# A change to a kernel

A Trainium2 kernel in Tile. Each change is traced through the code before it is run; then its result is given, and at the end why.

## The inputs

From the reference program:

~~~python
D_MODEL = 2048
BATCH = 1
SEQ = 256
DEPTH = 1
POOL_WIDTH = D_MODEL // 4
POOL_WINDOWS = (2, 4, 8, 16)
N_POOL_GROUPS = len(POOL_WINDOWS)
POOL_GROUP = POOL_WIDTH // N_POOL_GROUPS
RWKV_WIDTH = D_MODEL - POOL_WIDTH
HEAD_SIZE = 64
N_RWKV_HEADS = RWKV_WIDTH // HEAD_SIZE
DECAY_LORA = 64
AAA_LORA = 64
GATE_LORA = 224
RWKV_IN = 3 * RWKV_WIDTH + DECAY_LORA + AAA_LORA + GATE_LORA
IN_WIDTH = POOL_WIDTH + RWKV_IN
D_FF = 5632
MACARON_WEIGHT = 0.5
N_SUBLAYERS = 3
N_MOD = 3
NORM_EPS = 1e-6
LN_X_EPS = 1e-5 * HEAD_SIZE
kernel_name = 'hybrid_pool_rwkv7_macaron_block'
_drawn_inputs = setup_inputs
def setup_inputs(seed: int = 0) -> dict:
    key = jax.random.key(seed)
    ks = jax.random.split(key, 32)
    f32 = jnp.float32
    L, D = DEPTH, D_MODEL
    def nrm(k, shape, scale):
        return jax.random.normal(k, shape, f32) * scale
    return {
        'x': nrm(ks[0], (BATCH, SEQ, D), 1.0),
        'c': nrm(ks[1], (BATCH, D), 1.0),
        'w_ada': nrm(ks[2], (L, D, N_SUBLAYERS * N_MOD * D), 0.1 * D ** -0.5),
        'b_ada': nrm(ks[3], (L, N_SUBLAYERS * N_MOD * D), 0.02),
        'norm_pre': 1.0 + nrm(ks[4], (L, N_SUBLAYERS, D), 0.05),
        'norm_post': 1.0 + nrm(ks[5], (L, N_SUBLAYERS, D), 0.05),
        'ffn1_w_gate': nrm(ks[6], (L, D, D_FF), D ** -0.5),
        'ffn1_w_up': nrm(ks[7], (L, D, D_FF), D ** -0.5),
        'ffn1_w_down': nrm(ks[8], (L, D_FF, D), D_FF ** -0.5),
        'w_in': nrm(ks[9], (L, D, IN_WIDTH), D ** -0.5),
        'mu_shift': jax.random.uniform(ks[10], (L, RWKV_IN), f32, 0.0, 1.0),
        'pool_w': nrm(ks[11], (L, N_POOL_GROUPS, POOL_GROUP, POOL_GROUP), POOL_GROUP ** -0.5),
        'pool_scale': 1.0 + nrm(ks[12], (L, POOL_WIDTH), 0.1),
        'w0': jax.random.uniform(ks[13], (L, RWKV_WIDTH), f32, -6.0, 1.0),
        'w2': nrm(ks[14], (L, DECAY_LORA, RWKV_WIDTH), 0.1 * DECAY_LORA ** -0.5),
        'a0': nrm(ks[15], (L, RWKV_WIDTH), 0.1),
        'a2': nrm(ks[16], (L, AAA_LORA, RWKV_WIDTH), 0.5 * AAA_LORA ** -0.5),
        'g2': nrm(ks[17], (L, GATE_LORA, RWKV_WIDTH), GATE_LORA ** -0.5),
        'k_k': 0.85 + nrm(ks[18], (L, RWKV_WIDTH), 0.05),
        'k_a': 1.0 + nrm(ks[19], (L, RWKV_WIDTH), 0.05),
        'r_k': nrm(ks[20], (L, N_RWKV_HEADS, HEAD_SIZE), 0.1),
        'lnx_w': 1.0 + nrm(ks[21], (L, RWKV_WIDTH), 0.05),
        'lnx_b': nrm(ks[22], (L, RWKV_WIDTH), 0.02),
        'w_out': nrm(ks[23], (L, D, D), D ** -0.5),
        'ffn2_w_gate': nrm(ks[24], (L, D, D_FF), D ** -0.5),
        'ffn2_w_up': nrm(ks[25], (L, D, D_FF), D ** -0.5),
        'ffn2_w_down': nrm(ks[26], (L, D_FF, D), D_FF ** -0.5),
    }
def setup_inputs(seed=0):
    import zlib
    import numpy as np
    out = dict(_drawn_inputs(seed))
    spreads = {}
    factors = {'w2': 8.0, 'k_k': 2.977, 'lnx_b': 5.743}
    for name, (base, spread) in spreads.items():
        noise = np.random.default_rng([zlib.crc32(name.encode()), seed]).standard_normal(out[name].shape)
        drawn = base * np.exp(spread * noise) if base else spread * noise
        out[name] = jnp.asarray(drawn.astype(out[name].dtype))
    for name, factor in factors.items():
        out[name] = (out[name] * factor).astype(out[name].dtype)
    return out
~~~

## The kernel

This version passes the check below. Parts that the changes do not touch are left out, as marked.

~~~python
from contextlib import ExitStack, nullcontext
import numpy as np
import concourse.bacc as bacc
import concourse.bass as bass
import concourse.tile as tile
from concourse import mybir
from concourse.bass_utils import run_bass_kernel_spmd
F32 = mybir.dt.float32
F32R = mybir.dt.float32r
AF = mybir.ActivationFunctionType
ALU = mybir.AluOpType
PSUM = bass.MemoryType.PSUM
P = 128
T = 256
D = 2048
KD = D // P
# ... lines 17 to 21 left out
MERGE = 4
# ... lines 23 to 30 left out
R = 1536
NP = R // P
RWKV_IN = 3 * R + 64 + 64 + 224
C = 64
NC = T // C
# ... lines 36 to 41 left out
def constant_pack():
    p, f = np.arange(P)[:, None], np.arange(P)[None, :]
    q, j = p % C, np.arange(C)[None, :]
    same = (p // C == f // C).astype(np.float32)
# ... lines 46 to 50 left out
    parts = {
# ... lines 52 to 65 left out
class Block:
    def __init__(self, ctx, tc, I, out):
        self.ctx, self.tc, self.nc, self.I, self.out = ctx, tc, tc.nc, I, out
# ... lines 69 to 81 left out
    def tile(self, pool, shape, dt=F32, tag=None, **kw):
        return pool.tile(shape, dt, tag=tag, name=self.name(tag), **kw)
    def constants(self):
        nc, const = self.nc, self.const
        width = sum(w for _, w in CONST_LAYOUT)
        ct = self.tile(const, [P, width], tag="consts")
        nc.sync.dma_start(ct[:, :P + 32], self.I["consts"][:, :P + 32])
        self.consts = ct
        at = 0
# ... lines 91 to 93 left out
        self.ones = self.tile(const, [P, P], tag="ones")
# ... lines 95 to 99 left out
    def load_columns(self, groups, psum):
# ... lines 101 to 115 left out
        for items, used in sets:
            st = self.work()[:, 0, :P]
# ... lines 118 to 120 left out
            ps = self.tile(psum, [P, 512], tag="mm")[:, :P]
# ... lines 122 to 137 left out
        for off, take, ct, at in self.col[key]:
# ... lines 139 to 142 left out
        for off, take, ct, at in self.col[key]:
# ... lines 144 to 146 left out
    def load(self, w, kt0, nkt, c0, nc_, tag="raw", bufs=None):
        raw = self.tile(self.raws, [P, nkt, nc_], tag=tag, **({"bufs": bufs} if bufs else {}))
        self.nc.sync.dma_start(
            raw, w[kt0 * P:(kt0 + nkt) * P, c0:c0 + nc_].rearrange("(k p) c -> p k c", p=P))
        return raw
    def split(self, raw, into=None):
        nc = self.nc
        shape = list(raw.shape)
        hi, lo = into(shape) if into else [self.tile(self.split_pool, shape, F32R, tag=t) for t in ("hi", "lo")]
        with self.tc.high_priority() if self.gates else self.tc.high_priority(self.split_ahead):
            a = nc.scalar.copy(hi, raw)
            d = nc.vector.tensor_tensor(lo, raw, hi.bitcast(F32), ALU.subtract)
        if self.gates:
            for op, gate in zip((a, d), self.gates.pop(0)):
                self.after(op, gate, "urgency")
        return hi, lo
    def mm3(self, ps, hi, lo, x, start, stop):
        nc = self.nc
# ... lines 165 to 170 stand in the diff
            if len(vs) == 1:
                tasks += [[(vs[0], c0, 512) for c0 in (h * 1024, h * 1024 + 512)] for h in range(2)]
            else:
                for q, (k0, n) in enumerate(FIRST_BLOCKS):
                    tasks.append([(v, k0 * P, n * P) for v in vs])
                    self.ada_end[vs, q] = 4 * len(tasks)
            self.ada_end[vs] = 4 * len(tasks)
        self.ada_tasks = [(cols, k0) for cols in tasks for k0 in range(0, KD, 4)]
        self.ada_pos = 0
        self.mod = self.tile(self.const, [P, 9, KD], tag="mod")
    def ada_step(self, psum):
        nc = self.nc
        if self.ada_pos == len(self.ada_tasks):
            return
        cols, k0 = self.ada_tasks[self.ada_pos]
# ... lines 186 to 192 stand in the diff
        for kk in range(k0, k0 + 4, per):
            raw = self.tile(self.raws, [P, per, 2, width], tag="ada", bufs=self.ada_bufs)
            w = self.I["w_ada"][kk * P:(kk + per) * P, :].rearrange("(k p) c -> p k c", p=P)
            if (v0, c0 + width) == (v1, c1):
                nc.sync.dma_start(raw.rearrange("p k j c -> p k (j c)"), w[:, :, v0 * D + c0:v0 * D + c0 + 2 * width])
            else:
                for j, (v, c, _) in enumerate(cols):
                    nc.sync.dma_start(raw[:, :, j, :], w[:, :, v * D + c:v * D + c + width])
            for i in range(per):
                ck = self.csilu[:, kk + i:kk + i + 1]
                if kk + i == 0:
# ... lines 204 to 209 stand in the diff
            if v0 != v1:
                for i in range(2 * n):
                    nc.tensor.matmul(ps[:, i:i + 1], acc[:, i // n, i % n * P:(i % n + 1) * P], self.ones[:, :1],
                                     start=True, stop=True)
            else:
                flip = self.tile(self.raws, [P, 2 * width], tag="ada", bufs=self.ada_bufs)
                nc.vector.transpose(flip, acc.rearrange("p j c -> p (j c)"))
                sums = self.tile(self.small, [P, 2 * n, 4], tag="sums")
                nc.vector.tensor_reduce(sums.rearrange("p k q -> p (k q)"), flip.rearrange("p (b t) -> p b t", t=32),
                                        mybir.AxisListType.X, ALU.add)
                for q in range(4):
                    nc.tensor.matmul(ps[32 * q:32 * q + 32, :], self.quads, sums[:, :, q], start=True, stop=True)
            for j, (v, c, _) in enumerate(cols):
                for a, m, ap in self.columns("b_ada", v * KD + c // P, n):
                    nc.vector.tensor_tensor(self.mod[:, v, c // P + a:c // P + a + m], ps[:, j * n + a:j * n + a + m],
                                            ap, ALU.add)
    def ada_finish(self, upto, psum):
        while self.ada_pos < self.ada_end[upto]:
            self.ada_step(psum)
# ... lines 229 to 252 left out
        self.ln_exp(out, out, AF.Exp, scale=-0.5)
# ... lines 254 to 257 left out
        return self.tile(self.small, [P, 1], tag="row", bufs=32)
# ... lines 259 to 274 left out
    def pre_rows(self, tt, k0, n):
        cs = slice(k0 * P, (k0 + n) * P)
        return self.nc.scalar.activation(self.y[:, tt, cs], self.x[:, tt, cs], AF.Copy, scale=self.rpre[tt])
    def pre_block(self, s, k0, n, psum, gates=False):
# ... lines 279 to 285 left out
            ps = self.tile(psum, [P, 512], tag="mm").rearrange("p (k t) -> p k t", k=2)
# ... lines 287 to 312 left out
    def post_begin(self, s, weight, more, psum, rows, junk):
        nc = self.nc
        g = self.tile(self.small, [P, KD], tag="gpost")
        for a, n, ap in self.columns("norm_post", s * KD, KD):
            nc.vector.scalar_tensor_tensor(g[:, a:a + n], self.mod[:, 3 * s + 2, a:a + n], 1.0, ap,
                                           ALU.add, ALU.mult)
        if weight != 1.0:
            nc.vector.tensor_scalar(g, g, weight, None, ALU.mult)
        ps = self.tile(psum, [P, 512], tag="mm")
        nc.tensor.transpose(ps[:KD, :P], g, self.ident)
        flat = self.tile(self.small, [KD, P], tag="grow", bufs=1)
        nc.vector.tensor_copy(flat, ps[:KD, :P])
        dram = self.tile(self.dram, [D], tag="g")
        nc.scalar.dma_start(dram.rearrange("(k p) -> k p", p=P), flat)
        for h, row in enumerate(rows):
            nc.scalar.dma_start(row, dram[h * 1024:(h + 1) * 1024].partition_broadcast(P))
        self.post_g, self.junk, self.more = rows, junk, more
        self.stats = self.tile(self.small, [P, 2, 3, 5], tag="stats")
        self.base, self.chain = {}, ([], [])
    def post_rows(self, cb, tt, c0, n, y, total=None):
        nc = self.nc
        cs = slice(cb * 512 + c0, cb * 512 + c0 + n)
# ... lines 335 to 338 left out
        st = lambda i: self.stats[:, tt, i, piece:piece + 1]
# ... lines 340 to 422 left out
    def post_zz(self, tt):
        self.rzz[tt] = self.row()
        return self.nc.vector.tensor_scalar(self.rzz[tt], self.stats[:, tt, 2, 4:5], self.base[tt][:, 2:3], self.rpost[tt],
                                            ALU.add, ALU.mult)
    def post_new(self, tt):
        self.up[tt] = self.row()
        return self.nc.vector.tensor_scalar(self.up[tt], self.rzz[tt], self.xz[tt], self.rpost[tt], ALU.add, ALU.mult)
    def pre_rsqrt(self, tt):
        parts = self.rsqrt_row(self.up[tt], *self.xbias[tt], 1.0 / D)
        self.rpre[tt] = parts[0]
        return parts
    def post_update(self, tt, k0, n):
        cs = slice(k0 * P, (k0 + n) * P)
        x = self.x[:, tt, cs]
        return self.nc.vector.scalar_tensor_tensor(x, self.y[:, tt, cs], self.rpost[tt], x, ALU.mult, ALU.add)
    def rows_mm(self, ps, tt, hi, lo, x, start, stop):
        nc = self.nc
        ts = slice(tt * P, (tt + 1) * P)
# ... lines 441 to 459 stand in the diff
                    held.append(piece)
                    continue
                for b in range(len(parts)):
                    use(b, *piece)
# ... lines 464 to 469 stand in the diff
        nc = self.nc
        for q, (b0, bn) in enumerate(blocks):
            block(b0, bn)
            for i, (w, c0, n, outs, parts) in enumerate(loads):
                k0, kn = b0, bn
                if parts is not None and b0 + bn <= MERGE:
                    if b0 + bn < MERGE:
                        tick(q, i)
                        continue
                    k0, kn = 0, MERGE
                raw = self.load(w, k0, kn, c0, n)
                tick(q, i)
                nk = min(kn, (512 if self.gates else piece) // n)
                row, t0, t1 = outs, 0, KD - 1
                if parts is not None:
                    banks = [outs() for _ in parts]
                    row = [((2 * b + j) * P, bank[:, j, :], j == 0, j == 1) for b, bank in enumerate(banks)
                           for j in range(2)]
                    t0, t1 = k0, k0 + kn - 1
                for pc in range(0, kn, nk):
                    hi, lo = self.split(raw[:, pc:pc + nk, :])
                    for off, ps, first, last in row:
                        for k in range(nk):
                            kt = k0 + pc + k
                            cs = slice(off, off + P)
                            self.mm3(ps, hi[:, k, cs], lo[:, k, cs], self.hT[:, kt],
                                     first and kt == t0, last and kt == t1)
                if parts is not None:
                    for part, bank in zip(parts, banks):
                        if k0 == 0:
# ... lines 500 to 506 stand in the diff
        acts = []
        bank = lambda: self.tile(mm, [P, 2, T], tag="mm")
        pair = lambda dt: self.tile(actp, [P, 2, 2, T], dt, tag="act")
        def tick(more=True):
            nonlocal chunk
            chunk += 1
            if more and int(chunk / every) > int((chunk - 1) / every):
                self.ada_step(mm)
        def act(gate, up, spare=False):
            nonlocal last
            s = self.tile(actp, [P, 2, T], tag="silu", bufs=2)
            last = nc.scalar.activation(s, gate, AF.Silu)
            nc.vector.tensor_tensor(s, s, up, ALU.mult)
            a = self.work_as(F32R) if spare else pair(F32R)
            nc.scalar.copy(a[:, :, 0, :], s)
            nc.vector.tensor_tensor(a[:, :, 1, :], s, a[:, :, 0, :].bitcast(F32), ALU.subtract)
            acts.extend([a[:, 0], a[:, 1]])
# ... lines 524 to 531 left out
        for i in range(0, len(spilled), 2):
            for which, w in enumerate((wg, wu)):
                parts = [a[:, :, which, :] for a in spilled[i:i + 2]]
# ... lines 535 to 541 left out
        for gi, n in enumerate(groups):
            for f in range(f0 if gi else FF_OUTER + spill, f0 + n, 2):
                pss = []
                for w in (wg, wu):
                    ps = bank()
                    pss.append(ps)
                    for kc in range(2):
                        raw = self.load(w, 8 * kc, 8, f * P, 2 * P)
                        tick()
                        for pc in range(2):
                            hi, lo = self.split(raw[:, 4 * pc:4 * pc + 4, :])
                            for c in range(2):
                                for k in range(4):
                                    kt = 8 * kc + 4 * pc + k
                                    cs = slice(c * P, (c + 1) * P)
# ... lines 557 to 560 left out
            if final:
# ... lines 562 to 564 left out
                total = self.tile(actp, [P, 1024], tag="act")
                post_begin(rows, [junk[:, i, :] for i in range(2)])
            for cb in range(4):
                apart = final and cb == 3
                banks = [self.tile(mm, [P, 512], tag="mm") for _ in range(3 if apart else 2)]
                def load(kc):
                    raw = self.load(wd, f0 + 4 * kc, 4, cb * 512, 512)
                    tick(not final)
                    return raw
                def done(tt, c0, n, ps):
                    y = self.y[:, tt, cb * 512 + c0:cb * 512 + c0 + n]
                    if gi == 0:
                        nc.vector.tensor_copy(y, ps)
                    elif final:
                        t = total[:, tt * 512 + c0:tt * 512 + c0 + n]
                        self.post_rows(cb, tt, c0, n, t, lambda: nc.vector.tensor_tensor(t, y, ps, ALU.add))
                    else:
# ... lines 582 to 588 stand in the diff
        self.nc.sync.dma_start(self.x[:, tt, :], self.I["x"][tt * P:(tt + 1) * P, :])
    def store(self, tt):
        for q in range(4):
            self.post_update(tt, 4 * q, 4)
            cs = slice(q * 512, (q + 1) * 512)
            self.nc.sync.dma_start(self.out[tt * P:(tt + 1) * P, cs], self.x[:, tt, cs])
    def shift(self, out, ps, key, i):
        nc = self.nc
        nc.scalar.activation(out, ps, AF.Copy, scale=self.column("1-" + key, i))
        nc.vector.scalar_tensor_tensor(out[:, 1:], ps[:, :T - 1], self.column(key, i), out[:, 1:],
                                       ALU.mult, ALU.add)
    def dense(self, w, c0, n, x, cb):
        ps = self.tile(self.mm, [P, 2, T], tag="mm")
        for kc in range(2):
            raw = self.load(w, 8 * kc, 8, c0, n * P)
            self.tick()
            for pc in range(4):
                hi, lo = self.split(raw[:, 2 * pc:2 * pc + 2, :])
                for c in range(n):
                    for k in range(2):
                        kt = 8 * kc + 2 * pc + k
                        cs = slice(c * P, (c + 1) * P)
# ... lines 611 to 618 left out
    def mixer(self, ctx):
        nc, tc, I = self.nc, self.tc, self.I
        pool = lambda name, bufs, **kw: ctx.enter_context(tc.tile_pool(name=name, bufs=bufs, **kw))
        self.chunks, self.every = 0, ADA_MIXER
        self.mm = pool("mmx", 2, space=PSUM)
        self.pa = pool("pa", 1, space=PSUM)
        self.w1 = pool("w1", 1)
        self.w2p = pool("w2p", 2)
        self.split_pool = pool("splitx", 4)
        self.gp = pool("gp", 3)
        self.work = lambda: self.tile(self.gp, [P, 4, T], tag="G")
        w_in = I["w_in"]
# ... lines 631 to 636 left out
        def lora(i, ps):
            if i == 0:
                self.shift(xa, ps, "mu_shift", 36)
                last.append(nc.scalar.activation(xw[:C, :], xa[:C, :], AF.Tanh))
            else:
                key, j = (("mu_shift", 37), ("mu_tail", 0))[i - 1]
                t = self.tile(self.small, [P, T], tag="t1", bufs=4)
                self.shift(t, ps, key, j)
                last.append(nc.scalar.activation(xg[:, i - 1, :], t, AF.Sigmoid))
# ... lines 646 to 658 stand in the diff
                                     (352 - P, banks[1][:, 0, :], True, True)], None)]
        for which in range(3):
            loads.append((w_in, POOL_WIDTH + which * R, 2 * P,
                          [(i * P, banks[2 + which][:, i, :], i == 0, i == 1) for i in range(2)], None))
        self.outer(BLOCKS, loads, lambda k0, n: self.next_block(1, k0, n, self.mm), lambda q, i: self.tick() if q >= 3 else None, 512)
        for i in range(3):
            lora(i, banks[i // 2][:, i % 2, :])
        self.use_ln_exp(last)
        self.xw, self.xa, self.xg = xw, xa, xg
        for i in range(2):
            for which in range(3):
                take(which, i, banks[2 + which][:, i, :])
        for g in range(NP // 2):
            lw = self.load_lora(g)
            if g:
                for which in range(3):
                    self.dense(w_in, POOL_WIDTH + which * R + g * 2 * P, 2, self.hT,
# ... lines 676 to 683 stand in the diff
            self.dense(w_in, h * 2 * P, 2, self.hT, lambda i, ps: self.pool_branch(2 * h + i, ps))
        for k in range(KD):
            y = self.yT[:, k, :]
            nc.scalar.copy(self.hT[:, k, 0, :], y)
            nc.vector.tensor_tensor(self.hT[:, k, 1, :], y, self.hT[:, k, 0, :].bitcast(F32), ALU.subtract)
        self.ada_finish((5,), self.mm)
        self.every = ADA_OUT
        rows = [self.tile(self.gp, [P, 1024], tag="G") for _ in range(2)]
# ... lines 692 to 710 stand in the diff
        pw = self.tile(self.w2p, [P, P], tag="pool_w", bufs=1)
        nc.sync.dma_start(pw, self.I["pool_w"][i])
        work = self.tile(self.gp, [P, 2, NC, P], tag="G").rearrange("p a c t -> p (a c t)")
        u, *s = [work[:, n * (PAD + T):(n + 1) * (PAD + T)] for n in range(3)]
        for t in [u] + s:
            nc.vector.memset(t[:, :PAD], 0.0)
        nc.scalar.copy(u[:, PAD:], ps)
        cur, step = u, 1
        while step < win:
            nxt = s[0] if cur is not s[0] else s[1]
            nc.vector.tensor_tensor(nxt[:, PAD:], cur[:, PAD:], cur[:, PAD - step:PAD + T - step], ALU.add)
            cur, step = nxt, 2 * step
        pooled = s[0] if cur is not s[0] else s[1]
        head, rest = slice(PAD, PAD + 16), slice(PAD + 16, PAD + T)
# ... lines 725 to 727 left out
        po = self.tile(self.pa, [P, 512], tag="sa")[:, :T]
        nc.tensor.matmul(po, pw, pooled[:, PAD:], start=True, stop=True)
        nc.scalar.activation(self.yT[:, i, :], po, AF.Copy, scale=self.column("pool_scale", i))
    def load_lora(self, g):
        nc, I = self.nc, self.I
        cs = slice(g * 2 * P, (g + 1) * 2 * P)
        w2 = self.tile(self.w2p, [C + 1, 2 * P], tag="lw2")
        a2 = self.tile(self.w2p, [P, 2 * P], tag="la2")
        g2 = self.tile(self.w2p, [P, 2, 2 * P], tag="lg2")
        nc.sync.dma_start(w2[:C, :], I["w2"][:, cs])
        nc.sync.dma_start(w2[C:C + 1, :], I["w0"][cs].rearrange("(n p) -> n p", n=1))
        nc.sync.dma_start(a2[C:, :], I["a2"][:, cs])
        nc.sync.dma_start(g2[:, 0, :], I["g2"][:P, cs])
# ... lines 741 to 747 stand in the diff
        hs = (slice(0, C), slice(C, P))
        t1 = lambda: self.tile(self.small, [P, T], tag="t1", bufs=4)
        sa = lambda: self.tile(self.pa, [P, 512], tag="sa")
        ga = lambda: self.tile(self.pa, [P, 512], tag="ga")
        ch = lambda t: t.rearrange("p (c t) -> p c t", c=NC)
        ps = sa()
        for tt in range(2):
            nc.tensor.matmul(ps[:, tt * P:(tt + 1) * P], self.xw[:, tt * P:(tt + 1) * P], w2[:, cs],
                             start=True, stop=True)
        nc.tensor.matmul(ps[:, T:], a2[C:, cs], self.xa[C:, :], start=True, stop=True)
        e = self.tile(self.w2p, [P, 2 * T], tag="sig", bufs=1)
        self.ln_exp(e[:, :T], ps[:, :T], AF.Exp, scale=-1.0)
        self.ln_exp(e[:, T:], ps[:, T:], AF.Exp, scale=-1.0, bias=self.column("-a0", j))
# ... lines 761 to 766 stand in the diff
        ps = sa()
        L, ns = ps[:, :T], ps[:, T:]
        for tt in range(2):
            nc.tensor.matmul(L[:, tt * P:(tt + 1) * P], sg[:, tt * P:(tt + 1) * P], self.tri, start=True, stop=True)
        nc.tensor.matmul(ns, self.blocks, sq, start=True, stop=True)
        W = self.tile(self.w2p, [P, NC, C + 1], tag="W")
        nc.vector.memset(W[:, :, 0:1], 1.0)
        self.ln_exp(W[:, :, 1:], ch(L), AF.Exp)
        Wi = self.tile(self.w2p, [P, T], tag="Wi", bufs=1)
        self.ln_exp(Wi, L, AF.Exp, scale=-1.0)
        n2, nrm = t1(), t1()
        nc.vector.tensor_scalar(n2, ns, 1e-24, None, ALU.max)
        self.rsqrt(nrm, None, n2, sq, None, None)
        kk = self.tile(self.w2p, [P, T], tag="kk", bufs=1)
        nc.vector.scalar_tensor_tensor(kk, k, k_k, nrm, ALU.mult, ALU.mult)
# ... lines 782 to 818 stand in the diff
        zb = lambda: self.tile(self.pa, [P, 512], tag="zb")
        ch = lambda t: t.rearrange("p (c t) -> p c t", c=NC)
        NB = C // B
        blk = lambda t: t.rearrange("p c (b t) -> p c b t", b=NB)
        bm = self.bmask.unsqueeze(1).unsqueeze(3).broadcast_to([P, NC, NB, B])
        ex = self.tile(self.w2p, [P, NC, NB, B], tag="pm")
        nc.vector.tensor_tensor(ex, blk(T1), bm, ALU.mult)
        comp = self.tile(self.w1, [P, NC, B], tag="comp")
        nc.vector.tensor_reduce(comp, ex.rearrange("p c b t -> p c t b"), mybir.AxisListType.X, ALU.add)
# ... lines 828 to 833 stand in the diff
        x = self.tile(self.w1, [P, NC, B], tag="x")
        nc.vector.tensor_copy(x, self.imask.unsqueeze(1).broadcast_to([P, NC, B]))
        for s_ in range(B - 1):
            n = B - 1 - s_
            tmp = self.tile(self.w1, [P, NC, B], tag="xt")
# ... lines 839 to 844 stand in the diff
        for c, h in units:
            nc.tensor.matmul(ps[hs[h], c], ZX[hs[h], c, 1], self.eye[hs[h]], start=True, stop=True)
# ... lines 847 to 858 stand in the diff
                nc.tensor.matmul(ps[hs[h], c, 1], pm[hs[h], c], ZX[hs[h], c, 1], start=True, stop=True)
            ZX = self.tile(self.w2p, [P, NC, 2, C], tag="ZX")
            if n < 4:
                nc.scalar.copy(ZX, ps)
# ... lines 863 to 868 stand in the diff
        ps = pb()[:, :NC * H].rearrange("p (c t) -> p c t", c=NC)
        for c, h in units:
            nc.tensor.matmul(ps[dn[h], c], T1[up[h], c, H:], ZX[up[h], c, 0, :H], start=True, stop=True)
# ... lines 872 to 900 stand in the diff
        G, ar, X, SV, S0, bt, W = (st[n] for n in ("G", "ar", "X", "SV", "S0", "bt", "W"))
        hs = (slice(0, C), slice(C, P))
        sb = lambda n: self.tile(self.pa, [P, 512], tag="sb")[:, :n]
        t2 = lambda: self.tile(self.w2p, [P, T], tag="t2", bufs=3)
        yp = self.tile(self.pa, [P, 512], tag="y")[:, :T]
        for c in range(NC):
            ps = sb(C)
            for h in range(2):
                q = hs[1 - h] if c == 0 else slice(0, P)
# ... lines 910 to 935 stand in the diff
        nc.tensor.matmul(ps, self.blocks, sq, start=True, stop=True)
        var, inv = t2(), t2()
        self.rsqrt(inv, ps, var, sq, 1.0 / C, LN_EPS)
        nc.vector.scalar_tensor_tensor(inv, yp, self.column("lnx_w", j), inv, ALU.mult, ALU.mult)
        nc.vector.scalar_tensor_tensor(inv, inv, self.column("lnx_b", j), st["bv"], ALU.add, ALU.add)
        ps = sb(T)
# ... lines 942 to 947 stand in the diff
        self.y = self.tile(self.big, [P, 2, D], tag="y")
        self.yT = self.y.rearrange("p t (k c) -> p (t k) c", c=T)
        self.hT = self.tile(self.big, [P, KD, 2, T], F32R, tag="hT")
        self.col = {}
        vec = lambda *names: [(n, I[n]) for n in names]
        self.csilu = self.tile(self.const, [P, KD], tag="csilu")
        nc.scalar.activation(self.csilu[:, :1], self.eps, AF.Silu)
        self.load_columns(vec("c"), mm)
        for a, n, ap in self.columns("c", 0, KD):
# ... lines 957 to 967 left out
        for tt in range(2):
            self.pre_begin(tt)
    def begin_rest(self, mm):
        nc, I = self.nc, self.I
# ... lines 972 to 975 left out
    def phase(self, ctx, raws, split, ada_bufs, split_ahead=0):
# ... lines 977 to 979 left out
        self.raws = ctx.enter_context(tc.tile_pool(name=self.name("raws"), bufs=raws))
        if split:
            self.split_pool = ctx.enter_context(tc.tile_pool(name=self.name("split"), bufs=split))
    def ffn_pools(self, ctx):
        tc = self.tc
        self.phase(ctx, 4, 4, 4)
        work = ctx.enter_context(tc.tile_pool(name=self.name("work"), bufs=2))
        self.work = lambda: self.tile(work, [P, 4, T], tag="work")
        self.work_as = lambda dt: self.tile(work, [P, 2, 2, T], dt, tag="work")
        mm = ctx.enter_context(tc.tile_pool(name=self.name("mm"), bufs=8, space=PSUM))
        return mm, ctx.enter_context(tc.tile_pool(name=self.name("act"), bufs=8))
    def run(self):
        I = self.I
        self.constants()
        with ExitStack() as ph:
            mm, actp = self.ffn_pools(ph)
            self.begin(mm)
            def block(k0, n):
                q = [b[0] for b in FIRST_BLOCKS].index(k0)
                self.ada_finish(((1, 0), q), mm)
                for tt in range(2):
                    self.pre_rows(tt, k0, n)
                self.pre_block(0, k0, n, mm)
            def tick(q, i):
                if q == len(FIRST_BLOCKS) - 1:
                    if i == 0:
                        self.begin_rest(mm)
                elif i in TICKS:
# ... lines 1008 to 1014 stand in the diff
        with ExitStack() as ph:
            mm, actp = self.ffn_pools(ph)
            def block(k0, n):
                self.next_block(2, k0, n, mm)
# ... lines 1019 to 1025 stand in the diff
FLAT = {"c", "b_ada", "norm_pre", "norm_post", "mu_shift", "pool_scale", "w0", "a0", "k_k", "k_a", "r_k",
        "lnx_w", "lnx_b"}
def host_layout(inputs):
    arrays = {}
    for n in NAMES:
        a = np.asarray(inputs[n])[0]
        arrays[n] = np.ascontiguousarray(a.reshape(-1) if n in FLAT else a)
    arrays["consts"] = constant_pack()
    return arrays
def kernel(**inputs):
    arrays = host_layout(inputs)
    nc = bacc.Bacc("TRN2", target_bir_lowering=False, num_devices=1)
    I = {n: nc.dram_tensor(f"in_{n}_dram", a.shape, F32, kind="ExternalInput").ap() for n, a in arrays.items()}
    out = nc.dram_tensor("out_0_dram", (T, D), F32, kind="ExternalOutput").ap()
    with tile.TileContext(nc) as tc, ExitStack() as ctx:
        Block(ctx, tc, I, out).run()
    r = run_bass_kernel_spmd(nc, [{f"in_{n}_dram": a for n, a in arrays.items()}], core_ids=[0])
    return np.asarray(r.results[0]["out_0_dram"]).reshape(1, T, D)
~~~

## The check

Each version is built for the chip and then run in the instruction-level simulator with its race detector on. The run must end, and the outputs must be finite and agree with the reference within bounds. A version can fail by a data race, a semaphore race, a deadlock, NaN or inf, wrong values, a read of memory that it has not written, or a refusal by the build. The simulator fills memory that was never written with NaN and refuses most reads of bytes that still belong to an earlier tile. Tile gives a tile its slot at its first write; tiles of one tag take their slots in the order in which the code first writes them, while other ready work may be reordered; a deadlock over slots is found when the kernel is built.

## Change 1, to the kernel above

~~~diff
--- before.py
+++ after.py
@@ -165,6 +165,10 @@
         nc.tensor.matmul(ps, hi, x[:, 0, :], start=start, stop=False)
         nc.tensor.matmul(ps, hi, x[:, 1, :], start=False, stop=False)
         nc.tensor.matmul(ps, lo, x[:, 0, :], start=False, stop=stop)
+    def warm(self, psum, n):
+        ps = self.tile(psum, [P, 512], tag="mm")
+        for _ in range(n):
+            self.nc.tensor.matmul(ps, self.ones, self.consts[:, :512], start=True, stop=True)
     def ada_begin(self, order):
         tasks, self.ada_end = [], {}
         for vs in order:
@@ -186,7 +190,6 @@
         width = cols[0][2]
         (v0, c0, _), (v1, c1, _) = cols
         per = 512 // width
-        self.ada_pos += 1
         if k0 == 0:
             self.acc = self.tile(self.accs, [P, 2, width], tag="acc")
         acc = self.acc
@@ -204,6 +207,7 @@
                     self.later(nc.vector.tensor_scalar(acc, raw[:, i], ck, None, ALU.mult))
                 else:
                     self.later(nc.vector.scalar_tensor_tensor(acc, raw[:, i], ck, acc, ALU.mult, ALU.add))
+        self.ada_pos += 1
         if k0 == KD - 4:
             n = width // P
             ps = self.tile(psum, [P, 512], tag="mm")[:, :2 * n]
@@ -441,19 +445,26 @@
         nc.tensor.matmul(ps, x[:, 0, ts], hi, start=start, stop=False)
         nc.tensor.matmul(ps, x[:, 0, ts], lo, start=False, stop=False)
         nc.tensor.matmul(ps, x[:, 1, ts], hi, start=False, stop=stop)
-    def rows_block(self, load, nkt, per, x, banks, apart, done, more=()):
-        parts = ((0, 0, 512), (1, 0, 256), (1, 256, 256)) if apart else ((0, 0, 512), (1, 0, 512))
+    def rows_block(self, load, nkt, per, x, banks, apart, done, more=(), warm=None, wide=1):
+        parts = ((0, 0, 512), (1, 0, 256), (1, 256, 256)) if apart else [
+            (tt, 512 * h, 512) for h in range(wide) for tt in range(2)]
         held = []
         def use(b, k0, hi, lo):
             tt, c0, n = parts[b]
-            cs = slice(c0, c0 + n)
+            cs = slice(c0 % 512, c0 % 512 + n)
             for k in range(per):
                 kt = k0 + k
                 self.rows_mm(banks[b][:, :n], tt, hi[:, k, cs], lo[:, k, cs], x(kt), kt == 0, kt == nkt - 1)
-        for kc in range(nkt // 4):
+        for kc in range(nkt // 4 * wide):
             raw = load(kc)
-            for pc in range(0, 4, per):
-                k0 = 4 * kc + pc
+            for pc in range(0, 4 // wide, per):
+                k0 = 4 // wide * kc + pc
+                if wide > 1:
+                    for h in range(wide):
+                        hi, lo = self.split(raw[:, pc:pc + per, 512 * h:512 * h + 512])
+                        for b in (2 * h, 2 * h + 1):
+                            use(b, k0, hi, lo)
+                    continue
                 n = len(held) if apart and k0 >= nkt - (4 + len(more)) * per else None
                 piece = (k0, *self.split(raw[:, pc:pc + per, :], more[n] if n is not None and n < len(more) else None))
                 if n is not None:
@@ -464,6 +475,8 @@
         for b, part in enumerate(parts):
             for piece in held:
                 use(b, *piece)
+            if apart and b == len(parts) - 1 and warm:
+                self.warm(warm, 5)
             with self.tc.high_priority() if apart else nullcontext():
                 done(*part, banks[b][:, :part[2]])
     def outer(self, blocks, loads, block, tick, piece):
@@ -500,7 +513,7 @@
                             nc.scalar.copy(part, bank)
                         else:
                             nc.vector.tensor_tensor(part, part, bank, ALU.add)
-    def ffn(self, wg, wu, wd, every, mm, actp, blocks, block, outer_tick, spill, spare, groups, post_begin, post_done):
+    def ffn(self, wg, wu, wd, every, mm, actp, blocks, block, outer_tick, spill, spare, groups, post_begin, post_done, ahead):
         nc = self.nc
         chunk = 0
         last = None
@@ -582,7 +595,7 @@
                         nc.vector.tensor_tensor(y, y, ps, ALU.add)
                     if apart and c0 + n == 512:
                         post_done(tt)
-                self.rows_block(load, n, 2, lambda k: acts[k], banks, apart, done)
+                self.rows_block(load, n, 2, lambda k: acts[k], banks, apart, done, warm=mm if ahead else None)
             f0 += n
             acts = []
     def load_x(self, tt):
@@ -646,13 +659,17 @@
         state, rkv = {}, {}
         def take(which, j, ps):
             t = self.tile(self.w2p, [P, T], tag="rkv"[which], bufs=4)
-            self.shift(t, ps, "mu_shift", which * NP + j)
+            with self.tc.high_priority(1000):
+                self.shift(t, ps, "mu_shift", which * NP + j)
             rkv[j, which] = t
-        def stage(n):
+        def stage(n, extra=None):
+            runs = [extra] if extra else []
+            if n - 1 in state:
+                runs.insert(0, self.rwkv_m(n - 1, state[n - 1]))
             if n - 2 in state:
-                self.rwkv_b(n - 2, state[n - 2])
-            if n - 1 in state:
-                self.rwkv_m(n - 1, state[n - 1])
+                runs.insert(0, self.rwkv_b(n - 2, state[n - 2]))
+            while runs:
+                runs = [run for run in runs if next(run, self) is not self]
         bank = lambda tag: self.tile(self.pa, [P, 2, T], tag=tag)
         banks = [bank(t) for t in ("sa", "ga", "pb", "zb", "sb")]
         loads = [(w_in, lora0, 352, [(0, banks[0][:, 0, :], True, False), (P, banks[0][:, 1, :], False, True),
@@ -676,8 +693,9 @@
                                lambda i, ps: take(which, 2 * g + i, ps))
             for i in range(2):
                 j = 2 * g + i
-                stage(j)
-                state[j] = self.rwkv_a(j, *(rkv[j, w] for w in range(3)), lw, i)
+                new = {}
+                stage(j, self.rwkv_a(new, j, *(rkv[j, w] for w in range(3)), lw, i))
+                state[j] = new
         stage(NP)
         stage(NP + 1)
         for h in range(2):
@@ -692,19 +710,20 @@
         junk = self.tile(self.gp, [P, 2, 512], tag="G")
         self.post_begin(1, 1.0, True, self.mm, rows, [junk[:, i, :] for i in range(2)])
         row = lambda t: self.tile(self.mm if t == "mm" else self.pa, [P, 512], tag=t)
-        for q, tags in enumerate((("mm", "mm"), ("sa", "ga"), ("pb", "zb"), ("sb", "y", "mm"))):
+        for q, tags in ((0, ("mm", "mm", "sa", "ga")), (2, ("pb", "zb")), (3, ("sb", "y", "mm"))):
             banks = [row(t) for t in tags]
             if q == 3:
                 self.ada_finish((6,), self.mm)
+            w = 2 if q == 0 else 1
             def load(kc):
-                raw = self.load(I["w_out"], 4 * kc, 4, q * 512, 512)
+                raw = self.load(I["w_out"], 4 // w * kc, 4 // w, q * 512, w * 512)
                 self.tick()
                 return raw
             def done(tt, c0, n, ps):
-                self.post_rows(q, tt, c0, n, ps)
+                self.post_rows(q + c0 // 512, tt, c0 % 512, n, ps)
             place = lambda tags: lambda shape: [self.tile(self.w2p, shape, F32R, tag=t) for t in tags]
             more = [place(t) for t in (("SV", "S0"), ("ZX", "bk")) * 2]
-            self.rows_block(load, KD, 1, lambda k: self.hT[:, k], banks, q == 3, done, more)
+            self.rows_block(load, KD, 1, lambda k: self.hT[:, k], banks, q == 3, done, more, self.mm, w)
     def pool_branch(self, i, ps):
         nc, win = self.nc, POOL_WINDOWS[i]
         PAD = 16
@@ -741,7 +760,7 @@
         self.later(nc.vector.memset(g2[:32, 1, :], 0.0))
         nc.sync.dma_start(g2[32:, 1, :], I["g2"][P:, cs])
         return w2, a2, g2
-    def rwkv_a(self, j, r, k, v, lw, i):
+    def rwkv_a(self, st, j, r, k, v, lw, i):
         nc = self.nc
         w2, a2, g2 = lw
         cs = slice(i * P, (i + 1) * P)
@@ -761,6 +780,7 @@
         self.ln_exp(e, e, AF.Ln, bias=1.0)
         self.ln_exp(e, e, AF.Exp, scale=-1.0)
         sg, a = e[:, :T], e[:, T:]
+        yield
         k_k = self.column("k_k", j)
         sq = t1()
         nc.scalar.activation(sq, k, AF.Square, scale=k_k)
@@ -782,37 +802,40 @@
         kp = t1()
         nc.scalar.activation(kp, a, AF.Identity, bias=self.column("1-k_a", j), scale=self.column("k_a", j))
         nc.vector.tensor_tensor(kp, kp, k, ALU.mult)
+        yield
         ar = self.tile(self.w2p, [P, NC, 2, C], tag="ar", bufs=3)
         nc.vector.tensor_tensor(ar[:, :, 0, :], ch(kk), W[:, :, :C], ALU.mult)
         nc.vector.tensor_tensor(ar[:, :, 1, :], ch(r), W[:, :, 1:], ALU.mult)
         nc.vector.tensor_tensor(kk, kk, a, ALU.mult)
-        bk = self.tile(self.w2p, [P, NC, 2, C], tag="bk")
-        for h in range(2):
-            nc.vector.scalar_tensor_tensor(bk[hs[h], :, h, :], ch(kk)[hs[h]], -1.0, ch(Wi)[hs[h]],
-                                           ALU.mult, ALU.mult)
-            nc.vector.tensor_tensor(bk[hs[h], :, 1 - h, :], ch(kp)[hs[h]], ch(Wi)[hs[h]], ALU.mult)
+        bk = self.tile(self.w2p, [P, NC, 3, C], tag="bk")
+        nc.vector.tensor_tensor(bk[:, :, 0, :], ch(kp), ch(Wi), ALU.mult)
+        nc.scalar.copy(bk[:, :, 2, :], bk[:, :, 0, :])
+        nc.vector.scalar_tensor_tensor(bk[:, :, 1, :], ch(kk), -1.0, ch(Wi), ALU.mult, ALU.mult)
+        pairs = [[bk[hs[h], c, 1 - h:3 - h, :].rearrange("p a t -> p (a t)") for c in range(NC)] for h in range(2)]
         G = self.tile(self.gp, [P, 2, NC, P], tag="G")
         T1 = self.tile(self.w2p, [P, NC, C], tag="T1")
         gm = self.gmask.unsqueeze(1).broadcast_to([P, NC, P])
         eye = self.eye.unsqueeze(1).broadcast_to([P, NC, C])
-        for h in range(2):
+        for h in (1, 0):
             ps = ga().rearrange("p (c t) -> p c t", c=NC)
             for c in range(NC):
-                nc.tensor.matmul(ps[:, c, :], bk[hs[h], c].rearrange("p a t -> p (a t)"),
+                nc.tensor.matmul(ps[:, c, :], pairs[h][c],
                                  ar[hs[h], c].rearrange("p a t -> p (a t)"), start=True, stop=True)
             nc.vector.tensor_tensor(G[:, h], ps, gm, ALU.mult)
             nc.vector.tensor_tensor(T1[hs[h]], G[hs[h], h, :, :C], eye[hs[h]], ALU.add)
             nc.scalar.copy(G[hs[h], h, :, :C], ar[hs[h], :, 0, :])
+        yield
         rk = t1()
         nc.vector.scalar_tensor_tensor(rk, r, self.column("r_k", j), kp, ALU.mult, ALU.mult)
         ps = sa()[:, :T]
         nc.tensor.matmul(ps, self.blocks, rk, start=True, stop=True)
         bv = self.tile(self.w2p, [P, T], tag="bv", bufs=3)
         nc.vector.tensor_tensor(bv, ps, v, ALU.mult)
-        return dict(G=G, ar=ar, W=W, bv=bv, g2=g2, cs=cs, T1=T1, bk=bk, v=v)
+        st.update(G=G, ar=ar, W=W, bv=bv, g2=g2, cs=cs, T1=T1, pairs=pairs, v=v)
+        yield
     def rwkv_m(self, j, st):
         nc = self.nc
-        T1, bk, v, W = (st[n] for n in ("T1", "bk", "v", "W"))
+        T1, pairs, v, W = (st[n] for n in ("T1", "pairs", "v", "W"))
         hs = (slice(0, C), slice(C, P))
         units = [(c, h) for c in range(NC) for h in range(2)]
         pb = lambda: self.tile(self.pa, [P, 512], tag="pb")
@@ -828,6 +851,12 @@
         dg = self.tile(self.w2p, [P, NC, B, B], tag="pm")
         nc.vector.tensor_tensor(dg, comp.unsqueeze(2).broadcast_to([P, NC, B, B]),
                                 self.imask.unsqueeze(1).unsqueeze(3).broadcast_to([P, NC, B, B]), ALU.mult)
+        bt = self.tile(self.w2p, [P, NC, P], tag="bt")
+        for h, bank in enumerate((zb, pb)):
+            ps = ch(bank()[:, :T])
+            for c in range(NC):
+                nc.tensor.transpose(ps[:, c, :], pairs[h][c], self.ident[hs[h], hs[h]])
+            nc.scalar.copy(bt[:, :, hs[h]], ps)
         ps = pb()[:, :NC * B * B]
         nc.tensor.matmul(ps, self.same, dg.rearrange("p c s t -> p (c s t)"), start=True, stop=True)
         ps = ps.rearrange("p (c s t) -> p c s t", c=NC, s=B)
@@ -839,6 +868,18 @@
             nc.vector.tensor_tensor(tmp[:, :, :n], ps[:, :, s_, s_ + 1:],
                                     x[:, :, s_:s_ + 1].broadcast_to([P, NC, n]), ALU.mult)
             nc.vector.tensor_tensor(x[:, :, s_ + 1:], x[:, :, s_ + 1:], tmp[:, :, :n], ALU.add)
+        yield
+        SV = self.tile(self.w2p, [P, NC, 2, C], tag="SV")
+        S0 = self.tile(self.w2p, [P, NC, 2, C], tag="S0")
+        ps = ch(zb()[:, :T])
+        for c, h in units:
+            nc.tensor.matmul(ps[hs[1 - h], c], v[hs[h], c * C:(c + 1) * C], self.center[hs[h]], start=True, stop=True)
+        for h in range(2):
+            nc.scalar.copy(SV[hs[1 - h], :, h, :], ps[hs[1 - h]])
+            nc.scalar.copy(S0[hs[1 - h], :, h, :], ps[hs[1 - h]])
+        wc = self.tile(self.w2p, [P, NC, 1], tag="wc")
+        nc.vector.tensor_copy(wc, W[:, :, C:])
+        yield
         ZX = self.tile(self.w2p, [P, NC, 2, C], tag="ZX")
         nc.vector.tensor_tensor(blk(ZX[:, :, 1, :]), x.unsqueeze(2).broadcast_to([P, NC, NB, B]), bm, ALU.mult)
         ps = ch(pb()[:, :T])
@@ -847,12 +888,14 @@
         nc.scalar.copy(ZX[:, :, 0, :], ps)
         X = self.tile(self.w2p, [P, NC, C], tag="X")
         for n in range(LEVEL0, 5):
+            yield
             ps = ch(pb()[:, :T])
             for c, h in units:
                 nc.tensor.matmul(ps[hs[h], c], T1[hs[h], c], ZX[hs[h], c, 0], start=True, stop=True)
             pm = self.tile(self.w2p, [P, NC, C], tag="pm")
             nc.vector.tensor_tensor(pm, ps, self.lmask[:, n * C:(n + 1) * C].unsqueeze(1).broadcast_to([P, NC, C]),
                                     ALU.mult)
+            yield
             ps = zb().rearrange("p (c z t) -> p c z t", c=NC, z=2)
             for c, h in units:
                 nc.tensor.matmul(ps[hs[h], c, 0], ZX[hs[h], c, 1], pm[hs[h], c], start=True, stop=True)
@@ -863,6 +906,7 @@
             else:
                 nc.scalar.copy(ZX[:, :, 0, :], ps[:, :, 0, :])
                 nc.scalar.copy(X, ps[:, :, 1, :])
+        yield
         up = [slice(h * C, h * C + C // 2) for h in range(2)]
         dn = [slice(h * C + C // 2, (h + 1) * C) for h in range(2)]
         H = C // 2
@@ -872,29 +916,13 @@
         pm = self.tile(self.w2p, [P, NC, C], tag="pm")
         nc.scalar.copy(pm[dn[0], :, :H], ps[dn[0]])
         nc.vector.tensor_copy(pm[dn[1], :, :H], ps[dn[1]])
+        yield
         ps = zb()[:, :NC * H].rearrange("p (c t) -> p c t", c=NC)
-        for c, h in units:
+        for c, h in [(c, 1 - h) for c, h in units]:
             nc.tensor.matmul(ps[up[h], c], pm[dn[h], c, :H], X[dn[h], c, H:], start=True, stop=True)
         nc.scalar.copy(X[up[0], :, H:], ps[up[0]])
         nc.vector.tensor_copy(X[up[1], :, H:], ps[up[1]])
-        SV = self.tile(self.w2p, [P, NC, 2, C], tag="SV")
-        S0 = self.tile(self.w2p, [P, NC, 2, C], tag="S0")
-        ps = ch(pb()[:, :T])
-        for c, h in units:
-            nc.tensor.matmul(ps[hs[1 - h], c], v[hs[h], c * C:(c + 1) * C], self.center[hs[h]], start=True, stop=True)
-        for h in range(2):
-            nc.scalar.copy(SV[hs[1 - h], :, h, :], ps[hs[1 - h]])
-            nc.scalar.copy(S0[hs[1 - h], :, h, :], ps[hs[1 - h]])
-        wc = self.tile(self.w2p, [P, NC, 1], tag="wc")
-        nc.vector.tensor_copy(wc, W[:, :, C:])
-        bkw = self.tile(self.w2p, [P, NC, 2 * C], tag="bkw", bufs=1)
-        nc.vector.tensor_tensor(bkw, bk.rearrange("p c a t -> p c (a t)"),
-                                W[:, :, C:].broadcast_to([P, NC, 2 * C]), ALU.mult)
-        bt = self.tile(self.w2p, [P, NC, P], tag="bt")
-        ps = zb().rearrange("p (c t) -> p c t", c=NC)
-        for c in range(NC):
-            nc.tensor.transpose(ps[:, c, :], bkw[:, c, :], self.ident)
-        nc.vector.tensor_copy(bt, ps)
+        yield
         st.update(X=X, SV=SV, S0=S0, bt=bt, W=wc)
     def rwkv_b(self, j, st):
         nc = self.nc
@@ -910,26 +938,33 @@
                 nc.tensor.matmul(ps[hs[h]], G[q, h, c, :C], S0[q, c, h, :], start=True, stop=True)
             rh = self.tile(self.w2p, [P, C], tag="rh")
             nc.scalar.copy(rh, ps)
+            yield
             ps = sb(C)
             for h in range(2):
                 nc.tensor.matmul(ps[hs[h]], X[hs[h], c], rh[hs[h]], start=True, stop=True)
             nc.scalar.copy(SV[hs[0], c, 0, :], ps[hs[0]])
             nc.vector.tensor_copy(SV[hs[1], c, 1, :], ps[hs[1]])
+            yield
             if c < NC - 1:
+                if c:
+                    sw = self.tile(self.w2p, [P, C], tag="sw", bufs=1)
+                    for h in range(2):
+                        nc.scalar.activation(sw[hs[h], :], S0[hs[h], c, h, :], AF.Copy, scale=W[hs[h], c, :])
                 ps = sb(C)
-                for h in range(2):
+                for h in (1, 0):
                     nc.tensor.matmul(ps[hs[h]], bt[:, c, hs[h]], SV[:, c, h, :], start=True, stop=True)
                 for h in range(2):
                     if c == 0:
-                        nc.scalar.copy(S0[hs[h], 1, h, :], ps[hs[h]])
+                        nc.scalar.activation(S0[hs[h], 1, h, :], ps[hs[h]], AF.Copy, scale=W[hs[h], c, :])
                     else:
-                        nc.vector.scalar_tensor_tensor(S0[hs[h], c + 1, h, :], S0[hs[h], c, h, :],
-                                                       W[hs[h], c, :], ps[hs[h]], ALU.mult, ALU.add)
+                        nc.vector.scalar_tensor_tensor(S0[hs[h], c + 1, h, :], ps[hs[h]], W[hs[h], c, :],
+                                                       sw[hs[h], :], ALU.mult, ALU.add)
             ts = slice(c * C, (c + 1) * C)
-            for h in range(2):
+            for h in (1, 0):
                 nc.tensor.matmul(yp[hs[h], ts], SV[:, c, h, :], G[:, h, c, C:], start=True, stop=c == 0)
                 if c > 0:
                     nc.tensor.matmul(yp[hs[h], ts], S0[hs[h], c, h, :], ar[hs[h], c, 1, :], start=False, stop=True)
+            yield
         sq = t2()
         nc.scalar.activation(sq, yp, AF.Square)
         ps = sb(T)
@@ -942,6 +977,7 @@
         for kt in range(2):
             nc.tensor.matmul(ps, st["g2"][:, kt, st["cs"]], self.xg[:, kt, :], start=kt == 0, stop=kt == 1)
         nc.vector.tensor_tensor(self.yT[:, 4 + j, :], inv, ps, ALU.mult)
+        yield
     def begin(self, mm):
         nc, I = self.nc, self.I
         self.x = self.tile(self.big, [P, 2, D], tag="x")
@@ -1008,7 +1044,7 @@
                     self.ada_step(mm)
             self.ffn(I["ffn1_w_gate"], I["ffn1_w_up"], I["ffn1_w_down"], ADA_FFN1, mm, actp, FIRST_BLOCKS, block, tick,
                      FF_SPILL, (FF_SPILL + FF_OUTER) // 2 - 8, GROUPS1,
-                     lambda *a: (self.ada_finish((3,), mm), self.post_begin(0, 0.5, True, mm, *a)), lambda tt: None)
+                     lambda *a: (self.ada_finish((3,), mm), self.post_begin(0, 0.5, True, mm, *a)), lambda tt: None, True)
         with ExitStack() as ph:
             self.phase(ph, 2, 0, 2, 300)
             self.mixer(ph)
@@ -1019,7 +1055,7 @@
             self.ffn(I["ffn2_w_gate"], I["ffn2_w_up"], I["ffn2_w_down"], ADA_FFN2, mm, actp, BLOCKS,
                      block, lambda q, i: None, 0, 0, GROUPS2,
                      lambda *a: (self.ada_finish((8,), mm), self.post_begin(2, 0.5, False, mm, *a)),
-                     self.store)
+                     self.store, False)
 NAMES = ("x", "c", "w_ada", "b_ada", "norm_pre", "norm_post", "ffn1_w_gate", "ffn1_w_up", "ffn1_w_down",
          "w_in", "mu_shift", "pool_w", "pool_scale", "w0", "w2", "a0", "a2", "g2", "k_k", "k_a", "r_k",
          "lnx_w", "lnx_b", "w_out", "ffn2_w_gate", "ffn2_w_up", "ffn2_w_down")
~~~

### Trace

1. The hunks in order, without judgement.
   - `warm`: an `mm` PSUM tile, matmuls of `ones` by `consts[:, :512]`.
   - `ada_step`: `self.ada_pos += 1` moves below the accumulate loop.
   - `rows_block`: `wide`, `warm`, new `parts`, column modulo.
   - `ffn`: passes `warm` when `ahead`.
   - `mixer`: `take` at high priority; `stage` runs generators in turn; `new` dict; `w_out` columns 0 to 1023 in one pass over `mm, mm, sa, ga`.
   - `rwkv_a`: generator; `bk` has three slots, `pairs` views; head order 1, 0.
   - `rwkv_m`: `bt` transposed unweighted from `pairs`, using `zb` and `pb`; `SV`, `S0`, `wc` earlier; `bkw` removed.
   - `rwkv_b`: `sw` added, W applied to the matmul result, head order 1, 0.

2. `warm`: does it read defined data, and can its slot come? `ones` and `consts` are constants. The printed masks alone (ident 128, quads 32, `lmask` to column 320, `gmask` 128) exceed 512 columns. The later constant DMA is in left-out lines. Output [128, 512] fp32 is one bank. Five writes with `start=True, stop=True` go to one tile on one engine, and the Trainium skill says matmuls start and complete in program order. In the mixer's q=3 the banks take one of two `mm` slots; the other needs only earlier ada work. In ffn1, eight slots stand against three banks.

3. `ada_pos`: between the old and new place, printed lines read `cols, k0`, already taken. No return is printed between. The `k0 == KD - 4` branch follows the increment, so `ada_step` still advances one task per call.

4. Wide `w_out`. w=2: trips `range(16 // 4 * 2)` = 8. Trip 0 loads rows of k-tiles 0,1, columns 0..1023, [128, 2, 1024], as many bytes as [128, 4, 512]. pc=0: k0=0; h=0 uses banks 0,1 (tt 0,1), h=1 uses banks 2,3. Trip 4: k0=8,9. Trip 7: k0=14,15, stop at 15. `cs` = 0..511 for c0=512 by the modulo. `parts` = (0,0),(1,0),(0,512),(1,512); `done` calls `post_rows(0 + c0 // 512, tt, 0, 512)`. q=2 with wide 1 gives k0 = 4·kc+pc as before; q=3 keeps c0 = 0 or 256, hence `q + 0`. ffn, per 2, is unchanged. Numbers agree.

5. Do the ticks inside q=0 deadlock on `mm`? Both slots belong to banks 0 and 1 for seven of the eight ticks, and an `ada_step` at its last k0 needs an `mm` tile. Its write waits until `done` releases bank 0. Bank 0's completion needs `w_out` loads, splits and `hT`, none from that ada result; `ada_finish((5,))` precedes `post_begin`. Other ready work may pass the blocked matmul. The `ada` raws are a separate tag from `raw`. No cycle closes.

6. Generator order. Stage n runs `[b(n-2), m(n-1), a(n)]` until `next(run, self)` returns `self`; code after the last yield, such as `st.update` in m, therefore runs. `state[j] = new` comes after a finishes, so m(j) at stage j+1 finds `pairs`, and b(j) at j+2 finds `bt` and `wc`. stage(12) runs b(10), m(11); stage(13) runs b(11).

7. Slots under interleaving. PSUM: a uses sa, ga; m uses pb, zb; b uses sb, y; no tag is shared between generators. G, ar and bv have three slots: j-2, j-1, j live together, and j+1 needs j-2, which b ends in stage j. SV, S0, X, bt, `wc`: created in stage j+1, last read at j+2; creation at j+2 takes the slot of j-1, finished at j+1. bk, T1, W: stage j to j+1, two slots. `lg2` of group g is read through stage 2g+3, within group g+1. V tiles: at most three of four. t1: `rk` takes n2's slot, free before rsqrt ends, while `kp` survives the yield. `high_priority(1000)` on `shift` waits only on earlier-coded slots. None of these waits points forward to a dependant.

8. `bk`: is the head order kept? Old head 0: (-kk, kp); head 1: (kp, -kk). New slots: 0 kp, 1 -kk, 2 kp. `1 - h:3 - h` gives slots 1,2 for head 0 and 0,1 for head 1: identical. Each view is 128 contiguous columns on 64 partitions. Slot 2 is written by the scalar copy after slot 0.

9. `bt`. Transpose of [64, 128] with `ident[hs[h], hs[h]]` [64, 64], operands on the same partitions, gives [128, 64]; four c make 256 columns of one bank. Head 0 lands in zb, head 1 in pb, so two row tiles do not share a bank; the Trainium skill requires separation there. `bt[:, :, hs[h]]` covers both halves. Then `pb` is taken again for the `same` product, after the copy. `x` is finished before the yield, so rebinding `ps` is harmless. The SV product moves to zb, each head writing quadrants opposite its rows, disjoint from the other head.

10. State update. Old: S' = W·S + (W·bk)ᵀSV. New: W is per output partition, so W·(bkᵀSV) + `sw`, with sw = W·S: equal. c=0 has no S: `activation(..., scale=W)`. c=1,2 write both halves of `sw` before the vector op; c=3 skips. `S0[hs[h], 0, h]` is never written, and c=0 reads only `hs[1 - h]`; the y product skips S0 at c=0. The vector op has one PSUM tensor and both SBUF operands on the same start partition. Unweighted terms carry 1/W, already used in G; a sum of large finite terms scaled back keeps its relative error.

11. Reversed heads: each y pair runs SV then S0 for one head, and `first_mm` of the other head touches other quadrants. In the X correction the reversal only changes the sequence of disjoint outputs.

12. Space: bk grows 1024 bytes in two buffers (+2048), bkw leaves (-2048), sw adds 256. The total cannot be formed, but growth is small.

13. Weighing: no printed line leads to a failure. The riskiest access is the unweighted `bt` built from `pairs` views; `bk[hs[h], c, 1 - h:3 - h, :]` together with the scale by `W[hs[h], c, :]` closes it. The residual risk is the `mm` slots in the wide pass and the left-out lines. The forecast is that the version passes.

Verdict before the run: it passes the check (chance of passing: 82 in 100).

### Result

The version passed the check.

## Why change 1 passed

A near version failed with a data race:

~~~text
PsumBankConflict: PSUM bank conflict (core 0): PE WRITE(zb_1344_9107) and the earlier PE WRITE(zb_1344_9107) both use PSUM bank 5, partitions 0-31, and nothing orders them: the earlier instruction is PE instruction #6003 and engine PE is only synchronized with PE instructions through #5981. PSUM collision: two Tensor Engine matmuls from different row tiles (stationary operands at SBUF partitions 0 and 64, tiling mode 64x128) write the same PSUM bank quadrant (partitions 0-127 and 0-127) without ordering. The PE array runs different row tiles of one tiling mode concurrently; on trn2 this is NRT error 1004 (PSUM_COLLISION) at 4 or more fp32 columns per matmul and silently wrong sums at 1-2 col [cut]
~~~

From that version to this one:

~~~diff
--- before.py
+++ after.py
@@ -852,12 +852,13 @@
         nc.vector.tensor_tensor(dg, comp.unsqueeze(2).broadcast_to([P, NC, B, B]),
                                 self.imask.unsqueeze(1).unsqueeze(3).broadcast_to([P, NC, B, B]), ALU.mult)
+        bt = self.tile(self.w2p, [P, NC, P], tag="bt")
+        for h, bank in enumerate((zb, pb)):
+            ps = ch(bank()[:, :T])
+            for c in range(NC):
+                nc.tensor.transpose(ps[:, c, :], pairs[h][c], self.ident[hs[h], hs[h]])
+            nc.scalar.copy(bt[:, :, hs[h]], ps)
         ps = pb()[:, :NC * B * B]
         nc.tensor.matmul(ps, self.same, dg.rearrange("p c s t -> p (c s t)"), start=True, stop=True)
         ps = ps.rearrange("p (c s t) -> p c s t", c=NC, s=B)
-        bt = self.tile(self.w2p, [P, NC, P], tag="bt")
-        tp = zb().rearrange("p (c t) -> p c t", c=NC)
-        for c, h in units:
-            nc.tensor.transpose(tp[:, c, hs[h]], pairs[h][c], self.ident[hs[h], hs[h]])
-        nc.scalar.copy(bt, tp)
         x = self.tile(self.w1, [P, NC, B], tag="x")
         nc.vector.tensor_copy(x, self.imask.unsqueeze(1).broadcast_to([P, NC, B]))
~~~

The place most easily broken is the new `bt` transpose. Each `pairs[h][c]` sits on 64 partitions, so the two heads use different PE row tiles, and each result [128, 64] covers all 128 output partitions. The passing lines give each head its own PSUM tile: `for h, bank in enumerate((zb, pb))`, then `ps = ch(bank()[:, :T])`. Head 0 writes `zb`, head 1 writes `pb`; each is evacuated by `nc.scalar.copy(bt[:, :, hs[h]], ps)`.

The near version took one tile, `tp = zb()...`, and ran `for c, h in units:`, so consecutive transposes alternated heads into one bank. Its message fits exactly: both writes go to `zb_1344_9107`, bank 5, with stationary operands at partitions 0 and 64, mode 64x128, nothing ordering them. Different columns did not help.

The deciding rule is in the Trainium skill's PSUM page: different row tiles cannot access one PSUM bank at the same time, and software must prevent it. The message agrees. In the kernel before this change, `bkw` spanned all 128 partitions and was transposed with the full `self.ident`, so that transpose used no second row tile.

Other paired-head products write disjoint quadrants, such as `ps[hs[1 - h], c]` for `SV`, or, for `G`, call `ga()` anew for each head, where the single slot in `pa` makes the second head wait until the first is read. The pass in the simulator does not itself settle a chip run.

The trace in hindsight. The forecast was right. Step 9 decided it: "Head 0 lands in zb, head 1 in pb, so two row tiles do not share a bank" is the line whose absence sank the near version. The pass settles for the build and simulator step 13's doubt over the `mm` slots in the wide pass, which step 5 had argued away, and the space total that step 12 could not form. Step 2's mask widths partly rest on the left-out constant layout, and its constant DMA is unseen.

To carry over. When a full-partition transpose is replaced by per-head transposes whose operands start at partitions 0 and 64 and whose outputs span all 128 partitions, check that each row tile gets its own PSUM bank, or that the second head waits until the first is read, as with `ga()` here; separate columns of one bank are not enough.
